# A change to a kernel

A Trainium2 kernel in raw Bass. Each change is traced through the code before it is run; then its result is given, and at the end why.

## The inputs

From the reference program:

~~~python
D_MODEL = 1024
BATCH = 1
SEQ = 256
DEPTH = 2
N_MIXERS = 2
CONV_WIDTH = 3
HEAD_DIM = 64
N_Q_HEADS = D_MODEL // HEAD_DIM
N_KV_HEADS = 4
GROUP = N_Q_HEADS // N_KV_HEADS
WINDOW = 128
BLOCK = 128
D_FF = ((8 * D_MODEL // 3 + 255) // 256) * 256
QKV_WIDTH = (N_Q_HEADS + 2 * N_KV_HEADS) * HEAD_DIM
N_CONV_LAYERS = (DEPTH + 1) // 2
N_ATTN_LAYERS = DEPTH // 2
EPS = 1e-6
A_Q_HEADS = 8
A_KV_HEADS = 2
A_BLOCK = 128
ROPE_THETA = 10000.0
B_HEADS = 8
GRID_W = 64
NA_MAX_KH = 8
NA_KW = 16
NA_QBLOCK_W = 16
NA_SPAN_W = 2 * NA_KW
A_Q_DIM = A_Q_HEADS * HEAD_DIM
A_KV_DIM = A_KV_HEADS * HEAD_DIM
B_DIM = B_HEADS * HEAD_DIM
ATTN_IN = A_Q_DIM + 2 * A_KV_DIM + 3 * B_DIM
ATTN_OUT = A_Q_DIM + B_DIM
SSM_D_INNER = 2 * D_MODEL
SSM_HEAD_DIM = 64
SSM_HEADS = SSM_D_INNER // SSM_HEAD_DIM
SSM_GROUPS = 8
SSM_STATE = 128
SSM_CONV = 5
SSM_CHUNK = 128
SSM_CONV_DIM = SSM_D_INNER + 2 * SSM_GROUPS * SSM_STATE
SSM_IN = SSM_D_INNER + SSM_CONV_DIM + 2 * SSM_HEADS
LN_EPS = 1e-5
def setup_inputs(seed=0):
    out = dict(first_inputs(seed))
    for name, value in second_inputs(seed + 1).items():
        if name != "x":
            out[name + "_2"] = value
    return out
def setup_inputs(seed=0):
    import zlib
    import numpy as np
    out = dict(_drawn_inputs(seed))
    spreads = {}
    factors = {'attn_q_gain': 4.981,
     'attn_k_gain': 4.91,
     'attn_sinks': 24.669,
     'attn_sink_2': 56.764,
     'attn_rpb_2': 6.652,
     'ssm_conv_b_2': 5.511,
     'ssm_D_2': 6.99,
     'ssm_norm_w_2': 3.208}
    for name, (base, spread) in spreads.items():
        noise = np.random.default_rng([zlib.crc32(name.encode()), seed]).standard_normal(out[name].shape)
        drawn = base * np.exp(spread * noise) if base else spread * noise
        out[name] = __import__('jax').numpy.asarray(drawn.astype(out[name].dtype))
    for name, factor in factors.items():
        out[name] = (out[name] * factor).astype(out[name].dtype)
    return out
~~~

## The kernel

This version passes the check below. Parts that the changes do not touch are left out, as marked.

~~~python
import math
from contextlib import ExitStack
import numpy as np
import concourse.bass as bass
from concourse import mybir
F32 = mybir.dt.float32
F32R = mybir.dt.float32r
ALU = mybir.AluOpType
ACT = mybir.ActivationFunctionType
AX = mybir.AxisListType.X
P = 128
T = 256
MT = T // P
D = 1024
KT = D // P
SLOTS = 3
CHUNK = 2048
WIDE = CHUNK // KT
EPS = 1e-6
# ... lines 20 to 29 left out
SSM_TAPS = 5
TOP = 3
ACC = 4
HEADS = (0, 2, 1, 3)
N_CHUNKS = 202
CONV, FFN0, SWA, FFN1, NA, MLP0, SSM, MLP1 = 0, 16, 49, 59, 92, 105, 137, 170
class Signal:
    def __init__(self, sem):
        self.sem, self.at, self.n, self.known = sem, {}, 0, False
    def up(self, *key):
        self.n += 1
        assert self.at.setdefault(key, self.n) == self.n, key
        return self.sem, 1
    def __call__(self, *key):
        return self.sem, self.at[key] if self.known else 1
# ... lines 45 to 50 left out
def spread(ap, *dims):
    return bass.AP(ap.tensor, ap.offset, [list(ap.ap[0]), *[list(d) for d in dims]])
def f32(ap):
    return ap.bitcast(F32)
def build(nc, A):
    ctx = ExitStack()
    with ctx:
        def sem(name):
            return ctx.enter_context(nc.semaphore(name))
        signals = []
        def signal(name):
            signals.append(Signal(sem(name)))
            return signals[-1]
        at = [(nc.sbuf_base + 31) // 32 * 32]
        def place(name, shape, dtype=F32, offset=None):
            if offset is None:
                offset = at[0]
                at[0] += (int(np.prod(shape[1:])) * 4 + 31) // 32 * 32
            return nc.alloc_sbuf_tensor_at(name, shape, dtype, offset=offset), offset
        raw = [place(f"raw{s}", [P, CHUNK])[0] for s in range(SLOTS)]
        whi = [place(f"whi{s}", [P, CHUNK], F32R)[0] for s in range(SLOTS)]
        wlo = [place(f"wlo{s}", [P, CHUNK], F32R)[0] for s in range(SLOTS)]
        x, _ = place("x", [P, MT, D])
        h, h_at = place("h", [P, MT, D])
        act, act_at = place("act", [P, 2, KT, T], F32R)
        acthi, actlo = act[:, 0, :, :], act[:, 1, :, :]
        mixhi, mixhi_at = place("mixhi", [P, 2 * KT, T], F32R)
        mixlo, mixlo_at = place("mixlo", [P, 2 * KT, T], F32R)
        hidhi, hid_at = place("hidhi", [P, 3, 2, T], F32R)
        hidlo, _ = place("hidlo", [P, 3, 2, T], F32R)
        table, table_at = place("table", [P, TAB_N])
        params, _ = place("params", [P, PAR_N])
        rows, _ = place("rows", [P, ROW_N])
        small, _ = place("small", [P, 896])
        lnrow, lnrow_at = place("lnrow", [P, 2, D])
        zero, zero_at = place("zero", [P, 256], F32R)
# ... lines 87 to 92 stand in the diff
        prod_sb, _ = place("prod_sb", [P, 2, 2 * T], offset=shared + 2048)
        low_sb, _ = place("low_sb", [P, 2, 2, T], offset=shared + 8192)
        sum_sb, _ = place("sum_sb", [P, 2, 2, T], offset=shared + 12288)
        qkv, _ = place("qkv", [P, MT, QKV2], offset=shared)
        q_t = (place("q_hi", [P, 8, T], F32R, offset=shared + 18432)[0], mixlo[:, 0:KT, :])
        k_t = (place("k_hi", [P, 6, T], F32R, offset=shared + 26624)[0], place("k_lo", [P, 6, T], F32R, offset=hid_at)[0])
        head_squares, _ = place("head_squares", [P, MT, 4 * HD], offset=hid_at + 8192)
        bias, _ = place("bias", [P, 2, 4, T], offset=lnrow_at)
        bias_more, _ = place("bias_more", [P, 2, 4, T], offset=mixlo_at + 8192)
        rpb_spare, _ = place("rpb_spare", [P, 4, T], offset=hid_at + 8192)
        probs, _ = place("probs", [P, 2, 4, T], offset=h_at)
        probs_ring = [probs[:, 0, :, :], probs[:, 1, :, :], place("probs_more", [P, 4, T], offset=shared + 32768)[0][:, :, :]]
        probs_t, _ = place("probs_t", [P, 2, 2, 4, P], offset=mixhi_at + 8192)
        y, _ = place("ssm_y", [P, MT, SSM_INNER], offset=shared)
        z, _ = place("z", [P, 2, MT, 4 * P], offset=shared + 16384)
        ssm_small, _ = place("ssm_small", [P, 5, 128], offset=shared + 24576)
        bc_t, _ = place("bc_t", [P, 4, T], offset=mixhi_at)
        xs_t, _ = place("xs_t", [P, 2, 4, T], offset=mixhi_at + 4096)
        gram_all, _ = place("gram_all", [P, 2, 2 * T], offset=mixhi_at + 12288)
        xs, _ = place("xs", [P, 2, MT, 4 * P], offset=mixlo_at)
        xdec, _ = place("xdec", [P, 2, 4, HD], offset=mixlo_at + 10240)
        skipped, _ = place("skipped", [P, 2, 4, HD], offset=mixlo_at + 12288)
        carried, _ = place("carried", [P, 2, 4, HD], offset=mixlo_at + 14336)
        taps, _ = place("ssm_taps", [P, 2, 2, T], offset=hid_at)
        window, _ = place("ssm_window", [P, 2, 2, T + 4], offset=hid_at + 4096)
        decay, _ = place("decay", [P, 2, 2, 4 * P], offset=h_at)
        weight, _ = place("weight", [P, 2, 4, P], offset=table_at + 4 * TAB["dist"])
        exp_parts, _ = place("exp_parts", [P, 4, 4, 4, 8], F32R, offset=table_at + 4 * TAB["dist"])
# ... lines 121 to 131 left out
        def scratch(n):
            small_at[0] += n
            return small[:, small_at[0] - n:small_at[0]]
        minus_half = small[:, 0:64]
        ident = table[:, TAB["ident"]:TAB["ident"] + P]
        le, ge, gt, lt = (table[:, TAB[n]:TAB[n] + P] for n in ("le", "ge", "gt", "lt"))
        def bank2(b):
            return ps[:, b, :].rearrange("p (a n) -> p a n", a=2)
        def w8(t):
            return t[:, :].rearrange("p (k n) -> p k n", k=KT)
        def w4(t):
# ... lines 143 to 148 stand in the diff
        RMS, LN = ("conv", "ffn0", "swa"), ("na", "mlp0", "ssm", "mlp1")
        stats = {}
        for name, pieces in PIECES.items():
            if name in RMS:
# ... lines 153 to 160 stand in the diff
        mean = {n: scratch(MT) for n in (5, 6, 7, 8)}
        rms = {n: scratch(MT) for n in (0, 1, 2, 3, 5, 6, 7, 8)}
        head_total, head_mean, head_rms = ([scratch(MT * 4) for _ in range(6)] for _ in range(3))
        negated = scratch(24)
        rows_of = {st: [scratch(4 * 6) for _ in range(2)] for st in ("swa", "na")}
        rate = scratch(64)
        exp_seen = scratch(1)
# ... lines 168 to 173 stand in the diff
        rpb_landed = sem("rpb_landed")
        out_landed = sem("out_landed")
        multiplied, part, turned = signal("multiplied"), signal("part_multiplied"), signal("acts_turned")
        heads_turned, scored, probs_turned, mixed = (signal(n) for n in ("heads_turned", "scored", "probs_turned", "mixed"))
        dt_turned, xs_turned, bordered = (signal(n) for n in ("dt_turned", "xs_turned", "bordered"))
        gram, cum_summed, crossed, inner, y_turned = (signal(n) for n in ("gram", "cum_summed", "crossed", "inner", "y_turned"))
        parts_turned = signal("parts_turned")
        rounded, squared, act_hi = (signal(n) for n in ("chunk_rounded", "squared", "act_hi"))
# ... lines 182 to 188 left out
        split_by_vector, split_by_pool = signal("chunk_split"), signal("chunk_split_by_pool")
        added, stat, summed, scaled = (signal(n) for n in ("added", "stat", "summed", "scaled"))
        joined = signal("joined")
        act_lo, u_made, tap, conv_gated, mix_lo = (signal(n) for n in ("act_lo", "u_made", "tap", "conv_gated", "mix_lo"))
        prod, hid_lo, head_summed, head_normed, qk_lo = (
            signal(n) for n in ("prod", "hid_lo", "head_summed", "head_normed", "qk_lo"))
        biased, weigh_step, topped, normed, out_lo = (signal(n) for n in ("biased", "weigh_step", "topped", "normed", "out_lo"))
        near_biased, rope_step, roped, dt_step = (signal(n) for n in ("near_biased", "rope_step", "roped", "dt_step"))
# ... lines 197 to 203 stand in the diff
        xdec_made, skip_made, y_gated, y_scaled = (
            signal(n) for n in ("xdec_made", "skip_made", "y_gated", "y_scaled"))
        TURN_SECOND = {n: {(1, 1): (0,), (2, 0): (1,)} for n in (1, 3)} | {n: {(2, 0): (0,), (2, 1): (1,)} for n in (5, 7)}
# ... lines 207 to 284 left out
        def item(n):
            return n // MT, n % MT
        def sp_program(e):
# ... lines 288 to 298 stand in the diff
            def half_rows(c, w, n):
                a_ = w4(raw[c % SLOTS])
                b_ = w.rearrange("(k p) n -> p k n", p=P)[:, 4 * (n % 2):4 * (n % 2) + 4, 512 * (n // 2):512 * (n // 2) + 512]
                load(c, [(a_[:, 2 * k:2 * k + 2, :], b_[:, 2 * k:2 * k + 2, :]) for k in range(2)])
            def down(c, w, t):
                a_ = w2(raw[c % SLOTS])
# ... lines 305 to 357 left out
            for m in range(MT):
                for j in range(2):
                    e.wait_ge(*scaled(8, m, j))
                    e.dma_start(A["out"][0, m * P:(m + 1) * P, 512 * j:512 * j + 512], x[:, m, 512 * j:512 * j + 512]).then_inc(out_landed, 16)
            for landed in const_landed:
                e.wait_ge(landed, 16)
            e.wait_ge(out_landed, 16 * 2 * MT)
        def pe_program(e):
# ... lines 366 to 369 left out
            def keep_warm(n):
                for _ in range(n):
                    e.matmul(ps[:, TOP, 0:T], zero[:, 0:P], zero[:, :], start=True, stop=True)
            def feature_products(s, ks=range(KT), fs=range(2)):
                hi, lo = w8(whi[s]), w8(wlo[s])
                for f in fs:
                    out, cols = ps[:, s, f * T:(f + 1) * T], slice(f * P, (f + 1) * P)
# ... lines 377 to 427 left out
            def wide_chunk(c, i):
# ... lines 429 to 431 left out
                e.wait_ge(*rounded(c))
                wide_rounded(s, b)
                e.wait_ge(*split(c))
                wide_low(s, b).then_inc(*multiplied.up(c))
# ... lines 436 to 443 stand in the diff
                            e.matmul(bank2(f), hi[:, k, f * P:(f + 1) * P], act[:, :, k, :], start=k == 0, stop=False,
                                     skip_group_check=True)
                e.wait_ge(*split(CONV))
                wide_low(CONV, 0).then_inc(*multiplied.up(CONV))
                free[0] = free[1] = joined(CONV)
            def token_chunk(c, bank=None, between=()):
# ... lines 450 to 453 left out
                token_products(s, acthi, actlo, bank_of(b), 0)
                for work in between:
# ... lines 456 to 471 stand in the diff
                    if n == 4:
                        e.wait_ge(*added("ffn1", m, j))
                    else:
                        e.wait_ge(*scaled(n, m, j))
                    for k in range(4):
                        last = e.transpose(turn_bank(m, j)[:, k * P:(k + 1) * P], src[:, m, (4 * j + k) * P:(4 * j + k + 1) * P], ident)
                    last.then_inc(*turned.up(n, m, j))
            def first_wide_chunks(n, c):
                banks = [up_bank(c + i, i) for i in range(3)]
                for i in range(3):
# ... lines 482 to 484 left out
                    e.wait_ge(*rounded(c + i))
                    if i == 0:
                        for j in range(2):
                            e.wait_ge(*act_lo(n, 0, j))
# ... lines 489 to 494 left out
                for i in range(3):
                    s, b = (c + i) % SLOTS, banks[i]
                    for j in range(2):
                        if i == 0:
                            e.wait_ge(*act_lo(n, 1, j))
# ... lines 500 to 504 left out
            def first_token_chunks(n, c):
# ... lines 506 to 508 left out
                for j in range(2):
                    e.wait_ge(*act_lo(n, 0, j))
# ... lines 511 to 514 left out
                e.wait_ge(*rounded(c + 1))
# ... lines 516 to 519 left out
                for j in range(2):
                    e.wait_ge(*act_lo(n, 1, j))
# ... lines 522 to 791 left out
            def na():
# ... lines 793 to 798 left out
                cols = lambda c0: [lambda m: qkv[:, m, c0:c0 + P], lambda m: qkv[:, m, c0 + P:c0 + 2 * P]]
# ... lines 800 to 820 left out
            def ssm():
# ... lines 822 to 1005 left out
                out_products(1, 0, 1, range(4, KT)).then_inc(*multiplied.up(ssm_out(1, 0)))
                out_products(1, 1, 0, range(4, KT)).then_inc(*part.up("ssm", 0, 1))
# ... lines 1008 to 1011 left out
                out_products(1, 1, 1, range(4, KT)).then_inc(*multiplied.up(ssm_out(1, 1)))
# ... lines 1013 to 1016 left out
                turn_tile(7, 0, (1,))
                out_products(1, 3, 1, range(4, KT)).then_inc(*multiplied.up(ssm_out(1, 3)))
# ... lines 1019 to 1030 stand in the diff
            ffn("ffn1", FFN1, 3)
            na()
            mlp("mlp0", MLP0, 5)
            ssm()
            mlp("mlp1", MLP1, 7)
        def act_program(e):
            def hi(c):
# ... lines 1038 to 1044 stand in the diff
            def square(st, m, piece):
                if st not in RMS:
                    return
                n = D // PIECES[st]
                cols, at_ = slice(piece * n, (piece + 1) * n), m * (PIECES[st] + 1) + piece
                e.wait_ge(*added(st, m, piece))
# ... lines 1051 to 1062 stand in the diff
                    e.activation(acthi[:, 4 * j:4 * j + 4, m * P:(m + 1) * P],
                                 turn_bank(m, j).rearrange("p (k n) -> p k n", k=4), ACT.Copy).then_inc(*act_hi.up(n, m, j))
            def next_stage(n, st, c, projected=False):
# ... lines 1066 to 1082 left out
            def load_rows(n, *vs):
                if n in (2, 6, 8):
                    e.wait_ge(*scaled(n - 1, 1, 1))
                for k, v in enumerate(vs):
                    e.dma_start(lnrow[:, k, :], v.rearrange("(a d) -> a d", a=1).to_broadcast([P, D])).then_inc(rows_landed[n], 16)
            def copy_low(c, i, before):
# ... lines 1089 to 1092 left out
                e.activation(low_sb[:, i % 2, :, :], ps[:, b:b + 2, T:2 * T], ACT.Copy).then_inc(*low_copied.up(c))
            def conv(c0):
                for j in range(4):
                    c = c0 + 3 * j
                    hi(c + 2)
# ... lines 1098 to 1103 stand in the diff
                    e.activation(mixhi[:, 2 * j:2 * j + 2, :], y_sb[:, :, :], ACT.Copy).then_inc(*mix_hi.up(j))
            def project(st, c0, norm):
                if st == "conv":
# ... lines 1107 to 1109 left out
            def ffn(st, c0):
                last = D_FF // 256 - 1
                for t in range(last + 1):
                    for q in range(2):
# ... lines 1114 to 1124 left out
                        e.activation(hidhi[:, t % 3, q, :], prod_sb[:, q, 0:T], ACT.Copy).then_inc(*hid_hi.up(st, t, q))
# ... lines 1126 to 1129 left out
            def mlp(st, c0):
                last = D_FF2 // 256 - 1
                for t in range(last + 1):
# ... lines 1133 to 1141 left out
                    e.activation(hidhi[:, t % 3, :, :], prod_sb[:, 0, :].rearrange("p (a n) -> p a n", a=2),
                                 ACT.Copy).then_inc(*hid_hi.up(st, t, 0))
# ... lines 1144 to 1147 left out
            def turn_heads(st, key, b, dest, n, gain=None):
                e.wait_ge(*heads_turned(st, key))
                e.activation(dest[0][:, n:n + 2, :], bank2(b), ACT.Copy,
                             scale=column(gain, 0) if gain else 1.0).then_inc(*qk_hi.up(st, key))
            def attend(st):
# ... lines 1153 to 1166 left out
                def turn(n):
# ... lines 1168 to 1171 left out
                    e.activation(probs_t[:, par, 0:g["nk"], :, :].rearrange("p k u n -> p k (u n)"), ps[:, 4:4 + g["nk"], :],
                                 ACT.Copy).then_inc(*probs_copied.up(st, n))
# ... lines 1174 to 1290 left out
            def ssm():
# ... lines 1292 to 1314 left out
                        w = column("ssm_conv_w", 2 * 32 + first_tile + f)
# ... lines 1316 to 1382 left out
                def turn_y(half, k):
                    b, c = turn_place(half, k)
                    e.wait_ge(*y_turned(half, turned_with(half, k)))
                    e.activation((acthi, mixhi)[half][:, k, :], ps[:, b, c:c + T], ACT.Copy,
                                 scale=column("ssm_norm", KT * half + k)).then_inc(*y_hi.up(half, k))
# ... lines 1388 to 1481 left out
                load_rows(7, A["ln1_g_2"][1], A["ln1_b_2"][1])
                for k in range(4, KT):
                    turn_y(1, k)
# ... lines 1485 to 1505 stand in the diff
            ffn("ffn0", FFN0)
            swa(SWA)
            ffn("ffn1", FFN1)
            na(NA)
            load_rows(6, A["ln2_g_2"][0], A["ln2_b_2"][0])
# ... lines 1511 to 1514 left out
        def dve_program(e):
            def lo(c):
                if c >= N_CHUNKS:
                    return
                s = c % SLOTS
                e.wait_ge(*rounded(c))
                e.tensor_tensor(wlo[s][:, :], raw[s][:, :], f32(whi[s][:, :]), ALU.subtract).then_inc(*split_by_vector.up(c))
            def add(st, src, m, piece):
                n = D // PIECES[st]
                v, at_ = x[:, m, piece * n:(piece + 1) * n], m * PIECES[st] + piece
                if st in LN:
                    e.scalar_tensor_tensor(out=v, in0=v, scalar=ALPHA, in1=src, op0=ALU.mult, op1=ALU.add).then_inc(*added.up(st, m, piece))
                    e.wait_ge(*added(st, m, piece))
# ... lines 1528 to 1560 stand in the diff
                if n < 4:
                    e.wait_ge(*squared(st, m, PIECES[st] - 1))
                    e.wait_ge(*eps_set(st))
                    width = PIECES[st] + 1
                    e.tensor_reduce(mean_square[n][:, m:m + 1], stats[st][:, m * width:(m + 1) * width], AX,
                                    ALU.add).then_inc(*summed.up(n, m))
                    if m == 0:
                        e.wait_ge(rows_landed[n], 16)
                    e.wait_ge(*rms_made(n, m))
                    for j in range(2):
                        cols = slice(512 * j, 512 * j + 512)
                        e.scalar_tensor_tensor(out=h[:, m, cols], in0=x[:, m, cols], scalar=r, in1=lnrow[:, 0, cols],
                                               op0=ALU.mult, op1=ALU.mult).then_inc(*scaled.up(n, m, j))
                else:
                    width = 6 * PIECES[st]
                    e.wait_ge(*stat(st, m, PIECES[st] - 1))
                    e.bn_aggr(mean_var[n][:, 2 * m:2 * m + 2], stats[st][:, m * width:(m + 1) * width]).then_inc(*averaged.up(n, m))
                    e.wait_ge(*averaged(n, m))
                    e.tensor_scalar(mean[n][:, m:m + 1], mean_var[n][:, 2 * m + 1:2 * m + 2], LN_EPS, None, ALU.add).then_inc(*summed.up(n, m))
                    e.wait_ge(*summed(n, m))
                    if m == 0:
                        e.wait_ge(rows_landed[n], 32)
                    halves = [x[:, m, 512 * j:512 * j + 512] for j in range(2)]
# ... lines 1584 to 1587 left out
                    e.wait_ge(*rms_made(n, m))
                    for j, v in enumerate(halves):
                        e.wait_ge(*centred(n, m, j))
                        e.scalar_tensor_tensor(out=v, in0=v, scalar=r, in1=lnrow[:, 1, 512 * j:512 * j + 512],
                                               op0=ALU.mult, op1=ALU.add).then_inc(*scaled.up(n, m, j))
            def make_acts(n, m, js=(0, 1)):
                for j in js:
                    e.wait_ge(*act_hi(n, m, j))
                    e.tensor_tensor(actlo[:, 4 * j:4 * j + 4, m * P:(m + 1) * P], turn_bank(m, j).rearrange("p (k n) -> p k n", k=4),
                                    f32(acthi[:, 4 * j:4 * j + 4, m * P:(m + 1) * P]), ALU.subtract).then_inc(*act_lo.up(n, m, j))
# ... lines 1598 to 1619 left out
            def conv(c0):
                for j in range(4):
                    c = c0 + 3 * j
                    lo(c + 2)
                    join(c, 3 * j)
                    lo(c + 3)
# ... lines 1626 to 1648 stand in the diff
                                    ALU.subtract).then_inc(*mix_lo.up(j))
            def join(c, i):
                b = up_bank(c, i)
                e.wait_ge(*low_copied(c))
                e.tensor_tensor(sum_sb[:, i % 2, :, :], ps[:, b:b + 2, 0:T], low_sb[:, i % 2, :, :], ALU.add).then_inc(*joined.up(c))
# ... lines 1654 to 1674 left out
            def ffn(st, c0):
                last = D_FF // 256 - 1
                for t in range(last + 1):
                    for q in range(2):
# ... lines 1679 to 1689 left out
                        e.tensor_tensor(hidlo[:, t % 3, q, :], prod_sb[:, q, 0:T], f32(hidhi[:, t % 3, q, :]),
                                        ALU.subtract).then_inc(*hid_lo.up(st, t, q))
# ... lines 1692 to 1695 left out
            def mlp(st, c0):
                last = D_FF2 // 256 - 1
                product = prod_sb[:, 0, :].rearrange("p (a n) -> p a n", a=2)
                for t in range(last + 1):
# ... lines 1700 to 1711 left out
                    e.tensor_tensor(hidlo[:, t % 3, :, :], product, f32(hidhi[:, t % 3, :, :]), ALU.subtract).then_inc(*hid_lo.up(st, t, 0))
# ... lines 1713 to 1717 left out
            def turn_heads(st, key, b, dest, n, gain=None):
                e.wait_ge(*qk_hi(st, key))
                e.scalar_tensor_tensor(out=dest[1][:, n:n + 2, :], in0=bank2(b), scalar=column(gain, 0) if gain else 1.0,
                                       in1=f32(dest[0][:, n:n + 2, :]), op0=ALU.mult, op1=ALU.subtract).then_inc(*qk_lo.up(st, key))
# ... lines 1722 to 1915 left out
            def ssm():
# ... lines 1917 to 1965 left out
                            w = column("ssm_conv_w", t * 32 + first_tile + f)
# ... lines 1967 to 1982 left out
                    e.tensor_copy(part(2), less).then_inc(*parts_step.up("rounded"))
# ... lines 1984 to 2090 left out
                def sum_tile(m, pieces=(0, 1, 2, 3)):
                    for n in pieces:
                        if n % 2 == 0:
                            if m == 0:
                                e.wait_ge(*part("ssm", 0, n + 1))
                            else:
# ... lines 2097 to 2104 stand in the diff
            swa(SWA)
            ffn("ffn1", FFN1)
            na(NA)
# ... lines 2108 to 2110 left out
        def pool_program(e):
            def rsqrt(key, total, n, count, eps, mean_, out):
                e.tensor_scalar(mean_, total, 1.0 / n, eps, ALU.mult, ALU.add).then_inc(*mean_made.up(*key))
                e.wait_ge(*mean_made(*key))
                e.tensor_tensor(out, mean_, minus_half[:, 0:count], ALU.pow).then_inc(*rms_made.up(*key))
            def rms_norm(n):
                for m in range(MT):
                    e.wait_ge(*summed(n, m))
                    e.tensor_tensor(rms[n][:, m:m + 1], mean_square[n][:, m:m + 1], minus_half[:, 0:1], ALU.pow).then_inc(*rms_made.up(n, m))
            def lo(c):
                s = c % SLOTS
                e.wait_ge(*rounded(c))
                e.tensor_tensor(wlo[s][:, :], raw[s][:, :], f32(whi[s][:, :]), ALU.subtract).then_inc(*split_by_pool.up(c))
            def layer_norm(n):
                for m in range(MT):
                    e.wait_ge(*summed(n, m))
                    e.tensor_tensor(rms[n][:, m:m + 1], mean[n][:, m:m + 1], minus_half[:, 0:1], ALU.pow).then_inc(*rms_made.up(n, m))
                    if m == 0 and n in POOL_SPLITS:
                        e.wait_ge(*scaled(n, 0, 1))
                        lo(POOL_SPLITS[n])
            def ssm():
                def prepare(n):
                    (g, m), par = item(n), n % 2
                    src, c = (0, 32) if m == 1 else (1, 96)
# ... lines 2135 to 2151 left out
                def norm_pair(G):
                    e.wait_ge(*y_squared(4 * G + 3))
                    rsqrt(("pair", G), totals[:, 4 * G:4 * G + 4], 4 * HD, 4, 1e-5, pair_mean[G], pair_rms[G])
                    e.wait_ge(*rms_made("pair", G))
# ... lines 2156 to 2159 left out
                e.wait_ge(*act_lo(6, 1, 1))
                e.memset(window[:, :, :, :], 0.0).then_inc(*edges_cleared.up())
# ... lines 2162 to 2177 left out
                    gate_y(12 + k)
                norm_pair(3)
            e.memset(f32(zero[:, :]), 0.0).then_inc(*zeroed.up())
# ... lines 2181 to 2192 stand in the diff
            e.tensor_scalar(negated, rows[:, 0:24], -1.0, None, ALU.mult).then_inc(*sinks_negated.up())
            def head_rate(n):
                e.wait_ge(*head_summed(n))
                rsqrt(("head", n), head_total[n], HD, MT * 4, EPS, head_mean[n], head_rms[n])
# ... lines 2197 to 2203 left out
                    last = e.tensor_scalar(bias[:, n % 2, w, 0:nk], table[:, TAB["dist"] + m * T:TAB["dist"] + m * T + nk],
                                           -slope / SCALE, None, ALU.mult)
                last.then_inc(*bias_made.up(n))
            e.wait_ge(const_landed[TABLE_IN], 16)
            e.wait_ge(*scaled(2, 1, 1))
# ... lines 2209 to 2222 left out
            e.wait_ge(*scaled(3, 1, 1))
            rpb = A["rpb"]
            (sh, _), (sr, _), _ = rpb.ap
            for n in (1, 2, 3, 0):
# ... lines 2227 to 2229 left out
                for head in range(4 * g, 4 * g + 4):
                    for rr in range(2):
                        src = bass.AP(rpb.tensor, head * sh + (7 - 2 * m - rr) * sr, [[1, 64], [sr, 4], [1, 64]])
                        dst = rpb_mirrored(m, g)[64 * rr:64 * rr + 64, HEADS.index(head % 4), :]
                        e.dma_start(dst.rearrange("p (a n) -> p a n", a=4), src).then_inc(rpb_landed, 16)
# ... lines 2235 to 2260 left out
def spans(sizes):
    out, n = {}, 0
    for name, size in sizes:
# ... lines 2264 to 2272 stand in the diff
def shape_tables():
    t = np.arange(T)
    a, b = np.arange(P)[:, None], np.arange(P)[None, :]
    out = np.zeros((P, TAB_N), np.float32)
    def put(name, v):
        out[:, TAB[name]:TAB[name] + v.shape[1]] = v
# ... lines 2279 to 2285 left out
    dist = (t[:, None] - t[None, :]).astype(np.float32)
# ... lines 2287 to 2292 left out
    half = HD // 2
# ... lines 2294 to 2308 left out
def kernel(**inputs):
    import concourse.bacc as bacc
    from concourse.bass_utils import run_bass_kernel_spmd
    get = {k: np.asarray(v) for k, v in inputs.items()}
    def by_feature(v):
# ... lines 2314 to 2321 stand in the diff
                                     get["ssm_A_log_2"][0].reshape(-1), get["ssm_D_2"][0]])[None, :]
    rpb = get["attn_rpb_2"][0]
    arrays["rpb"] = np.ascontiguousarray(np.pad(rpb, ((0, 0), (0, 0), (48, 48)))[:, :, ::-1])
    nc = bacc.Bacc("TRN2", target_bir_lowering=False, num_devices=1)
    A = {name: nc.dram_tensor(f"in_{name}", a.shape, mybir.dt.from_np(a.dtype), kind="ExternalInput").ap()
         for name, a in arrays.items()}
    A["out"] = nc.dram_tensor("out", get["x"].shape, F32, kind="ExternalOutput").ap()
# ... lines 2329 to 2331 left out
~~~

## The check

Each version is built for the chip and then run in the instruction-level simulator with its race detector on. The run must end, and the outputs must be finite and agree with the reference within bounds. A version can fail by a data race, a semaphore race, a deadlock, NaN or inf, wrong values, a read of memory that it has not written, or a refusal by the build. The simulator fills memory that was never written with NaN and refuses most reads of bytes that still belong to an earlier tile.

## Change 1, to the kernel above

~~~diff
--- before.py
+++ after.py
@@ -87,6 +87,7 @@
         shared = at[0]
         ps = ctx.enter_context(nc.psum_tensor("ps", [P, 8, 512], F32))
         b_sb, _ = place("conv_b", [P, 2, T], offset=shared)
+        token_rate, _ = place("token_rate", [P, 2, T], offset=hid_at)
         u_sb, _ = place("conv_u", [P, 2, T + 2], offset=shared + 2048)
         y_sb, _ = place("conv_y", [P, 2, T], offset=shared + 2048 + 2112)
         gate_sb, _ = place("gate_sb", [P, 2, T], offset=shared)
@@ -143,6 +144,8 @@
             return t[:, :].rearrange("p (k n) -> p k n", k=KT // 2)
         def w2(t):
             return t[:, :].rearrange("p (k n) -> p k n", k=2)
+        def first_gain(k):
+            return table[:, TAB["gain"] + k:TAB["gain"] + k + 1]
         def column(name, k):
             return params[:, PAR[name] + k:PAR[name] + k + 1]
         PIECES = {"conv": 2, "ffn0": 2, "swa": 2, "ffn1": 2, "na": 2, "mlp0": 2, "ssm": 4, "mlp1": 2}
@@ -153,8 +156,7 @@
                 stats[name] = scratch(MT * (pieces + 1))
             elif name in LN:
                 stats[name] = scratch(MT * pieces * 6)
-        stats["in"] = scratch(5)
-        IN_PARTS = (slice(0, 2), slice(2, 5))
+        stats["in"] = scratch(2 * MT)
         NORM_OF = ["in", "conv", "ffn0", "swa", "ffn1", "na", "mlp0", "ssm", "mlp1"]
         mean_square = {n: scratch(MT) for n in (0, 1, 2, 3)}
         mean_var = {n: scratch(2 * MT) for n in range(5, 9)}
@@ -168,6 +170,7 @@
         totals = scratch(16)
         pair_mean, pair_rms = ([scratch(4) for _ in range(4)] for _ in range(2))
         raw_landed = [sem(f"raw_landed{s}") for s in range(SLOTS)]
+        first_landed = [sem(f"first_landed{n}") for n in range(2)]
         const_landed = [sem(f"const_landed{n}") for n in range(6)]
         X_IN, IDENT_IN, PARAMS_IN, TABLE_IN, ROWS_IN = (0, 1), 2, 3, 4, 5
         rows_landed = {n: sem(f"rows_landed{n}") for n in (1, 2, 3, 5, 6, 7, 8)}
@@ -197,7 +200,9 @@
         ssm_tap, edge_scaled, parts_step, rows_made = (signal(n) for n in ("ssm_tap", "edge_scaled", "parts_step", "rows_made"))
         decays_added, made, carry, summed_y, y_lo = (signal(n) for n in ("decays_added", "made", "carry", "summed_y", "y_lo"))
         averaged, centred = signal("averaged"), signal("centred")
-        eps_set, in_squared = signal("eps_set"), signal("in_squared")
+        eps_set, first_rounded = signal("eps_set"), signal("first_rounded")
+        rates_turned, rate_copied, rate_squared, u_scaled, y_rated = (
+            signal(n) for n in ("rates_turned", "rate_copied", "rate_squared", "u_scaled", "y_rated"))
         zeroed, halved, mean_made, rms_made = (signal(n) for n in ("zeroed", "halved", "mean_made", "rms_made"))
         cleared, sinks_negated, bias_made, edges_cleared = (
             signal(n) for n in ("u_cleared", "sinks_negated", "bias_made", "edges_cleared"))
@@ -288,11 +293,11 @@
             e.dma_start(x[:, 0, :], A["x"][0, 0:P, :]).then_inc(const_landed[X_IN[0]], 16)
             def load(c, halves):
                 if c == 1:
-                    e.wait_ge(raw_landed[0], 32)
+                    e.wait_ge(first_landed[0], 16)
                 if c >= SLOTS:
                     e.wait_ge(*split(c - SLOTS))
-                for dst, src in halves:
-                    e.dma_start(dst, src).then_inc(raw_landed[c % SLOTS], 16)
+                for n, (dst, src) in enumerate(halves):
+                    e.dma_start(dst, src).then_inc(raw_landed[c % SLOTS] if c else first_landed[n], 16)
             def columns(c, w, first):
                 a_, b_ = w8(raw[c % SLOTS]), w.rearrange("(k p) n -> p k n", p=P)[:, :, first:first + WIDE]
                 load(c, [(a_[:, 0:4, :], b_[:, 0:4, :]), (a_[:, 4:8, :], b_[:, 4:8, :])])
@@ -436,8 +441,11 @@
                 free[b] = free[b + 1] = joined(c)
             def first_chunk():
                 hi = w8(whi[CONV])
-                e.wait_ge(*rounded(CONV))
                 for p in range(4):
+                    if p == 0:
+                        e.wait_ge(*first_rounded())
+                    if p == 2:
+                        e.wait_ge(*rounded(CONV))
                     e.wait_ge(*act_lo(0, p))
                     for f in range(2):
                         for k in (2 * p, 2 * p + 1):
@@ -456,16 +464,19 @@
                     work()
                 token_products(s, acthi, actlo, bank_of(b), 1, opens=False).then_inc(*multiplied.up(c))
             def turn_input():
-                keep_warm(24)
                 for m in range(MT):
-                    for b in range(4):
-                        if b % 2 == 0:
-                            e.wait_ge(*scaled(0, m, b // 2))
-                        for k in (2 * b, 2 * b + 1):
-                            last = e.transpose(ps[:, ACC + b, (k % 2) * T + m * P:(k % 2) * T + (m + 1) * P],
-                                               h[:, m, k * P:(k + 1) * P], ident)
-                        if m:
-                            last.then_inc(*turned.up(0, b))
+                    e.wait_ge(const_landed[X_IN[m]], 16)
+                for k in range(KT):
+                    for m in range(MT):
+                        last = e.transpose(ps[:, ACC + k // 2, (k % 2) * T + m * P:(k % 2) * T + (m + 1) * P],
+                                           x[:, m, k * P:(k + 1) * P], ident)
+                    if k % 2:
+                        last.then_inc(*turned.up(0, k // 2))
+            def turn_rates():
+                for m in range(MT):
+                    e.wait_ge(*rms_made(0, m))
+                    last = e.transpose(ps[:, ACC, m * P:(m + 1) * P], spread(rms[0][:, m:], [0, P]), ident)
+                last.then_inc(*rates_turned.up())
             def turn_tile(n, m, js=(0, 1)):
                 src = h if n in (1, 2, 3) else x
                 for j in js:
@@ -1019,12 +1030,14 @@
                 free[0] = free[1] = added("ssm", 1, 1)
                 free[2], free[3] = added("ssm", 0, 3), added("ssm", 1, 3)
             e.wait_ge(*zeroed())
-            keep_warm(24)
+            keep_warm(20)
             e.wait_ge(const_landed[IDENT_IN], 16)
             turn_input()
             first_chunk()
             for n in range(1, 12):
                 wide_chunk(CONV + n, n)
+                if n == 1:
+                    turn_rates()
             project("conv", CONV + 12, 1, lambda p: mix_lo(p))
             ffn("ffn0", FFN0, 1)
             swa()
@@ -1038,7 +1051,7 @@
                 if c >= N_CHUNKS:
                     return
                 s = c % SLOTS
-                e.wait_ge(raw_landed[s], 32 * (c // SLOTS + 1))
+                e.wait_ge(raw_landed[s], 32 * (c // SLOTS + (s != 0)))
                 if c >= SLOTS:
                     e.wait_ge(*multiplied(c - SLOTS))
                 e.activation(whi[s][:, :], raw[s][:, :], ACT.Copy).then_inc(*rounded.up(c))
@@ -1051,12 +1064,17 @@
                 e.activation(h[:, m, cols], x[:, m, cols], ACT.Square, scale=1.0 / math.sqrt(D),
                              accum_out=stats[st][:, at_:at_ + 1]).then_inc(*squared.up(st, m, piece))
             def make_input_acts():
-                e.wait_ge(const_landed[PARAMS_IN], 16)
                 for b in range(4):
                     e.wait_ge(*turned(0, b))
                     for k in (2 * b, 2 * b + 1):
                         e.activation(acthi[:, k, :], bank2(ACC + b)[:, k % 2, :], ACT.Copy,
-                                     scale=column("norm_mixer0", k)).then_inc(*act_hi.up(0, k))
+                                     scale=first_gain(k)).then_inc(*act_hi.up(0, k))
+                e.wait_ge(first_landed[1], 16)
+                e.activation(whi[CONV][:, CHUNK // 2:], raw[CONV][:, CHUNK // 2:], ACT.Copy).then_inc(*rounded.up(CONV))
+            def square_input():
+                for m in range(MT):
+                    e.activation(h[:, m, :], x[:, m, :], ACT.Square, scale=1.0 / math.sqrt(D),
+                                 accum_out=stats["in"][:, 2 * m:2 * m + 1]).then_inc(*squared.up("in", m, 0))
             def make_acts(n, m):
                 for j in range(2):
                     e.wait_ge(*turned(n, m, j))
@@ -1098,6 +1116,9 @@
                     copy_low(c, 3 * j, c - 2 if j else None)
                     hi(c + 3)
                     copy_low(c + 1, 3 * j + 1, c - 1 if j else None)
+                    if j == 0:
+                        e.wait_ge(*rates_turned())
+                        e.activation(token_rate[:, 0, :], ps[:, ACC, 0:T], ACT.Copy).then_inc(*rate_copied.up())
                     hi(c + 4)
                     copy_low(c + 2, 3 * j + 2, c)
                     e.wait_ge(*conv_gated(j))
@@ -1485,21 +1506,16 @@
                 for n in (1, 2):
                     hi(ssm_out(1, n) + 2)
                 next_stage(7, "ssm", MLP1)
+            e.dma_start(table[:, 0:P + KT], A["table"][:, 0:P + KT]).then_inc(const_landed[IDENT_IN], 16)
             e.dma_start(x[:, 1, :], A["x"][0, P:T, :]).then_inc(const_landed[X_IN[1]], 16)
-            e.dma_start(table[:, 0:P], A["table"][:, 0:P]).then_inc(const_landed[IDENT_IN], 16)
             e.dma_start(params[:, :], A["params"]).then_inc(const_landed[PARAMS_IN], 16)
-            for m in range(MT):
-                n = (D, D // 2)[m]
-                e.wait_ge(const_landed[X_IN[m]], 16)
-                e.activation(h[:, m, 0:n], x[:, m, 0:n], ACT.Square, scale=1.0 / math.sqrt(D),
-                             accum_out=stats["in"][:, 2 * m:2 * m + 1]).then_inc(*squared.up("in", m, 0))
-            hi(0)
             make_input_acts()
             hi(1)
+            square_input()
             e.wait_ge(*act_lo(0, 3))
             load_rows(1, A["norm_ffn"][0])
             conv(CONV)
-            e.dma_start(table[:, P:], A["table"][:, P:]).then_inc(const_landed[TABLE_IN], 16)
+            e.dma_start(table[:, P + KT:], A["table"][:, P + KT:]).then_inc(const_landed[TABLE_IN], 16)
             e.dma_start(rows[:, :], A["rows"].to_broadcast([P, ROW_N])).then_inc(const_landed[ROWS_IN], 16)
             project("conv", CONV + 12, 1)
             load_rows(2, A["norm_mixer"][1])
@@ -1528,33 +1544,26 @@
                     e.bn_stats(stats[st][:, 6 * at_:6 * at_ + 6], v).then_inc(*stat.up(st, m, piece))
                 else:
                     e.tensor_tensor(v, src, v, ALU.add).then_inc(*added.up(st, m, piece))
-            def input_norm():
-                def mean(m):
-                    e.wait_ge(*squared("in", m, 0))
-                    if m:
-                        e.wait_ge(*in_squared())
-                    else:
-                        e.wait_ge(*eps_set("in"))
-                    e.tensor_reduce(mean_square[0][:, m:m + 1], stats["in"][:, IN_PARTS[m]], AX, ALU.add).then_inc(*summed.up(0, m))
-                e.wait_ge(const_landed[X_IN[1]], 16)
-                half = x[:, 1, 512:D]
-                e.tensor_tensor_reduce(out=h[:, 1, 512:D], in0=half, in1=half, scale=1.0 / D, scalar=0.0, op0=ALU.mult, op1=ALU.add,
-                                       accum_out=stats["in"][:, 3:4]).then_inc(*in_squared.up())
-                mean(0)
-                mean(1)
-                for m in range(MT):
-                    e.wait_ge(*rms_made(0, m))
-                    for j in range(2):
-                        cols = slice(512 * j, 512 * j + 512)
-                        e.tensor_scalar(h[:, m, cols], x[:, m, cols], rms[0][:, m:m + 1], None, ALU.mult).then_inc(*scaled.up(0, m, j))
+            def split_input():
                 for b in range(4):
                     e.wait_ge(*act_hi(0, 2 * b + 1))
                     for k in (2 * b, 2 * b + 1):
-                        last = e.scalar_tensor_tensor(
-                            out=actlo[:, k, :], in0=bank2(ACC + b)[:, k % 2, :], scalar=column("norm_mixer0", k),
-                            in1=f32(acthi[:, k, :]), op0=ALU.mult, op1=ALU.subtract)
+                        last = e.scalar_tensor_tensor(out=actlo[:, k, :], in0=bank2(ACC + b)[:, k % 2, :], scalar=first_gain(k),
+                                                      in1=f32(acthi[:, k, :]), op0=ALU.mult, op1=ALU.subtract)
                     last.then_inc(*act_lo.up(0, b))
-                lo(0)
+                for n, ready in enumerate((first_rounded(), rounded(CONV))):
+                    half = slice(n * CHUNK // 2, (n + 1) * CHUNK // 2)
+                    e.wait_ge(*ready)
+                    last = e.tensor_tensor(wlo[CONV][:, half], raw[CONV][:, half], f32(whi[CONV][:, half]), ALU.subtract)
+                last.then_inc(*split_by_vector.up(CONV))
+            def mean_input():
+                for m in range(MT):
+                    e.wait_ge(*squared("in", m, 0))
+                    if m == 0:
+                        e.wait_ge(*eps_set("in"))
+                    e.tensor_reduce(mean_square[0][:, m:m + 1], stats["in"][:, 2 * m:2 * m + 2], AX, ALU.add).then_inc(*summed.up(0, m))
+            def over_tiles(n):
+                return spread(token_rate[:, n, :], [0, 2], [1, T])
             def scale(n, m):
                 st = NORM_OF[n]
                 r = rms[n][:, m:m + 1]
@@ -1626,23 +1635,34 @@
                     if j == 0:
                         e.wait_ge(*cleared())
                     join(c + 1, 3 * j + 1)
+                    if j == 0:
+                        e.wait_ge(const_landed[PARAMS_IN], 16)
+                        e.wait_ge(*rate_copied())
+                        e.tensor_tensor(token_rate[:, 1, :], token_rate[:, 0, :], token_rate[:, 0, :], ALU.mult).then_inc(*rate_squared.up())
                     e.wait_ge(*joined(c + 1))
                     e.tensor_tensor(u_sb[:, :, 2:T + 2], sum_sb[:, (j + 1) % 2, :, :], sum_sb[:, j % 2, :, :], ALU.mult).then_inc(*u_made.up(j))
+                    if j == 0:
+                        e.wait_ge(*rate_squared())
+                    e.wait_ge(*u_made(j))
+                    e.tensor_tensor(u_sb[:, :, 2:T + 2], u_sb[:, :, 2:T + 2], over_tiles(1), ALU.mult).then_inc(*u_scaled.up(j))
                     for n in range(3):
                         for f in range(2):
                             w = column("conv_w", (2 - n) * KT + 2 * j + f)
                             src = u_sb[:, f, 2 - n:2 - n + T]
                             if n == 0:
                                 if f == 0:
-                                    e.wait_ge(*u_made(j))
+                                    e.wait_ge(*u_scaled(j))
                                 e.tensor_scalar(y_sb[:, f, :], src, w, None, ALU.mult).then_inc(*tap.up(j, n, f))
                             else:
                                 e.wait_ge(*tap(j, n - 1, f))
                                 e.scalar_tensor_tensor(out=y_sb[:, f, :], in0=src, scalar=w, in1=y_sb[:, f, :],
                                                        op0=ALU.mult, op1=ALU.add).then_inc(*tap.up(j, n, f))
+                    e.wait_ge(*tap(j, 2, 1))
+                    e.tensor_tensor(y_sb[:, :, :], y_sb[:, :, :], over_tiles(0), ALU.mult).then_inc(*y_rated.up(j))
                     lo(c + 4)
                     join(c + 2, 3 * j + 2)
                     e.wait_ge(*joined(c + 2))
+                    e.wait_ge(*y_rated(j))
                     e.tensor_tensor(y_sb[:, :, :], sum_sb[:, j % 2, :, :], y_sb[:, :, :], ALU.mult).then_inc(*conv_gated.up(j))
                     e.wait_ge(*mix_hi(j))
                     e.tensor_tensor(mixlo[:, 2 * j:2 * j + 2, :], y_sb[:, :, :], f32(mixhi[:, 2 * j:2 * j + 2, :]),
@@ -2097,8 +2117,9 @@
                                 e.wait_ge(*multiplied(ssm_out(1, n + 1)))
                         add("ssm", out_place(n, m), m, n)
                 next_stage(7, MLP1, sum_tile)
-            input_norm()
+            split_input()
             lo(1)
+            mean_input()
             conv(CONV)
             project("conv", CONV + 12, 1)
             ffn("ffn0", FFN0)
@@ -2181,12 +2202,12 @@
             e.memset(minus_half, -0.5).then_inc(*halved.up())
             for st in RMS:
                 e.memset(spread(stats[st][:, PIECES[st]:], [PIECES[st] + 1, MT], [1, 1]), EPS).then_inc(*eps_set.up(st))
-            for parts in IN_PARTS:
-                last = e.memset(stats["in"][:, parts.stop - 1:parts.stop], EPS)
-            last.then_inc(*eps_set.up("in"))
+            e.memset(spread(stats["in"][:, 1:], [2, MT], [1, 1]), EPS).then_inc(*eps_set.up("in"))
+            e.memset(u_sb[:, :, :], 0.0).then_inc(*cleared.up())
+            e.wait_ge(first_landed[0], 16)
+            e.tensor_copy(whi[CONV][:, 0:CHUNK // 2], raw[CONV][:, 0:CHUNK // 2]).then_inc(*first_rounded.up())
             e.wait_ge(*halved())
             rms_norm(0)
-            e.memset(u_sb[:, :, :], 0.0).then_inc(*cleared.up())
             rms_norm(1)
             rms_norm(2)
             e.wait_ge(const_landed[ROWS_IN], 16)
@@ -2264,9 +2285,9 @@
         out[name] = n
         n += size
     return out, n
-TAB, TAB_N = spans([("ident", P), ("le", P), ("ge", P), ("gt", P), ("lt", P), ("dist", 2 * T), ("window", 2 * T),
+TAB, TAB_N = spans([("ident", P), ("gain", KT), ("le", P), ("ge", P), ("gt", P), ("lt", P), ("dist", 2 * T), ("window", 2 * T),
                     ("near", 2 * T), ("cos", 2 * HD), ("sin", 2 * HD)])
-PAR, PAR_N = spans([("norm_mixer0", KT), ("conv_w", 3 * KT), ("q_gain", 1), ("k_gain", 1), ("ssm_conv_w", SSM_TAPS * 32),
+PAR, PAR_N = spans([("conv_w", 3 * KT), ("q_gain", 1), ("k_gain", 1), ("ssm_conv_w", SSM_TAPS * 32),
                     ("ssm_conv_b", 32), ("ssm_norm", 16), ("sum_head", 8), ("less_head", 8),
                     ("sum_of_pair", 4), ("less_of_pair", 4)])
 ROW, ROW_N = spans([("sinks1", 16), ("sinks2", 8), ("dt_bias", 64), ("a_log", 64), ("skip", 32)])
@@ -2314,8 +2335,9 @@
         return v.reshape(-1, P).T
     arrays = {name: np.ascontiguousarray(get[name]) for name in _WEIGHTS}
     arrays["table"] = shape_tables()
+    arrays["table"][:, TAB["gain"]:TAB["gain"] + KT] = by_feature(get["norm_mixer"][0])
     arrays["params"] = np.ascontiguousarray(np.concatenate([
-        by_feature(get["norm_mixer"][0]), by_feature(get["conv_w"][0]), by_feature(np.tile(get["attn_q_gain"][0], 2)),
+        by_feature(get["conv_w"][0]), by_feature(np.tile(get["attn_q_gain"][0], 2)),
         by_feature(np.tile(get["attn_k_gain"][0], 2)), by_feature(get["ssm_conv_w_2"][0]),
         by_feature(get["ssm_conv_b_2"][0]), by_feature(get["ssm_norm_w_2"][0]), head_columns()], 1))
     arrays["rows"] = np.concatenate([get["attn_sinks"][0], get["attn_sink_2"][0], get["ssm_dt_bias_2"][0],
~~~

### Trace

1. Hunks in order.
- `token_rate` [P,2,T] F32 (2 KiB) is placed at `hid_at`, over `hidhi`.
- `first_gain(k)` reads `table` at `TAB["gain"]`.
- `stats["in"]` goes from 5 columns to 4, and `IN_PARTS` goes.
- `first_landed` adds two semaphores; six signals are added and `in_squared` goes.
- SP: chunk 0's two halves increment `first_landed[0]` and `[1]`; chunk 1 waits on `first_landed[0]`.
- PE: `first_chunk` waits in halves, `turn_input` transposes `x`, and `turn_rates` writes bank 4.
- ACT: `hi` has new counts; `make_input_acts` scales by gain and rounds the second half of `whi[0]`. `square_input` fills `h` and `stats["in"]`, and the rate copy reads bank 4.
- DVE: `split_input`, `mean_input` and the rate multiplications in `conv` are new.
- Pool: the `u_sb` memset moves up, and a copy makes the first half of `whi[0]`.
- Host: `gain` moves from `params` to `table`, and the table DMAs are cut at P+KT.

2. Layout. `TAB` grows by 8 floats and `PAR` shrinks by 8, so the net is 0 bytes. `stats["in"]` shrinks, and `token_rate` overlays existing bytes. `TAB["dist"]` becomes 5*128+8=648, giving byte 2592 = 81*32, so `weight` and `exp_parts` stay aligned and still cover `dist` plus `window` (4096 bytes). The host writes `arrays["table"][:, TAB["gain"]:...]` with `by_feature`, so column k holds features k*128+p, as `first_gain(k)` needs.

3. Who loads `ident` and `gain`? ACT issues `table[:, 0:P + KT]` on `IDENT_IN`. PE waits `const_landed[IDENT_IN]` before `turn_input`, ACT waits `turned(0, b)` before reading `first_gain`, and DVE waits `act_hi`. The chain reaches every reader. The rest, `table[:, P + KT:]`, begins at `le`, so no column is lost.

4. Semaphore counts for slot 0. Chunk 0 leaves `raw_landed[0]` at 0. Chunk 3 adds 32, and `hi(3)` waits 32*(1+0)=32; chunk 6 waits 64. Slot 1: chunk 1 waits 32*(0+1)=32, chunk 4 waits 64. `hi(0)` is removed, so the zero threshold is never used. Each `first_landed` gets one DMA of 16, and every wait is for the full 16, as the Trainium skill's page on DMA bandwidth and descriptors requires.

5. Are the halves the right bytes? `w8` is (k n) with WIDE=256, so k 0..3 are elements 0..1023 = `CHUNK // 2`. Pool waits `first_landed[0]` and writes `whi[CONV][:, 0:1024]`; ACT waits `first_landed[1]` and writes the rest. PE at p=0,1 uses k 0..3 after `first_rounded`; at p=2 it waits `rounded(CONV)` for k 4..7. Pool's copy is SBUF to SBUF into an F32R tile, and `lo` on Pool already writes F32R tiles.

6. Reuse of slot 0. `split_input` waits `first_rounded()` and `rounded(CONV)`, then raises `split_by_vector` on its second subtraction; the first is ahead of it in DVE's FIFO. SP's load of chunk 3 waits `split(0)`, which follows Pool's and ACT's raw reads. `hi(3)` waits `multiplied(0)`, itself after PE's `split(CONV)` wait, so no reader of `whi[0]` remains.

7. Input transposes. PE waits both `X_IN`, then k=0: bank 4 columns 0 and 128; k=1: 256 and 384, then `turned(0,0)`; k=7 ends in bank 7 with `turned(0,3)`. ACT reads bank 4+b after that, and DVE reads it after `act_hi(0, 2 * b + 1)`, so no two engines share a bank. ACT's `square_input` reads `x` with no X_IN wait of its own, but its `turned` waits stand behind PE's two.

8. Statistics. Pool's memset with `[2, MT], [1, 1]` from column 1 sets columns 1 and 3 to EPS. ACT accumulates into 0 and 2. DVE reduces 0:2 and 2:4 after `squared` and `eps_set("in")`; the result is mean square plus EPS. Pool's `rms_norm(0)` waits `halved` and `summed(0, m)`.

9. Could the new waits form a cycle? PE passes chunk 1, then waits `rms_made(0,1)`. That needs DVE `mean_input`, after `lo(1)`, which needs ACT `hi(1)`; `square_input` comes next on ACT and needs nothing later. ACT's wait on `rates_turned` comes after `copy_low(c + 1)`, and chunk 1's products need `split(1)`, already made by `lo(1)`. DVE waits `rate_copied` after `join(c + 1)`, whose `low_copied` precedes the rate copy on ACT. No cycle appears.

10. `turn_rates` operand: `spread(rms[0][:, m:], [0, P])` is [P,P] with step 0. Transposed against `ident` it gives out[i,j]=rms[j] in every partition. For m=0,1 it fills bank 4 columns 0:128 and 128:256, and ACT copies 0:256. Earlier readers of bank 4 ended before `act_lo(0,0)`, on which `first_chunk` waited.

11. Could PE write bank 4 again before ACT's copy? `join` takes chunk 2's bank from `up_bank`, which is left out. Chunk 0 uses banks 0 and 1. If `up_bank(2, 2)` named bank 4, no printed wait would hold it for `rate_copied`, and the copy could read products. The printed lines do not show this, so the point stays open. The next bank-4 writes of `project` follow `mix_lo`, which is after `rate_copied` on DVE.

12. Algebra. Without the norm the chunk sums lack factor r[t]. `u` is the product of two, so it needs r²; `token_rate[:,1]` is that square. `over_tiles(1)` is [P,2,T] with step 0 over f and is applied to columns 2:T+2, leaving the zero pad. The taps then mix correctly scaled tokens. The third chunk lacks r[t], supplied by `over_tiles(0)` on `y_sb`. The factors match.

13. DVE ordering for j=0, 1, 3. At j=0 it waits `rate_copied`, then `rate_squared`, `u_made`, `u_scaled` before the first tap. `y_rated` waits `tap(j, 2, 1)`, whose count exceeds `tap(j, 2, 0)`. `conv_gated` waits `y_rated(j)`. At j=1 to 3 both rates are already complete. Overwriting `y_sb` on the next trip follows `mix_hi(j)`.

14. Removed waits. ACT no longer waits `PARAMS_IN`; DVE does at j=0 before `column("conv_w")`, and ACT's later reads follow `conv_gated`. `scaled(0, ...)` is no longer raised, and no printed line waits for it.

15. `token_rate` and `u_sb` lifetimes. The last `token_rate` read is `y_rated(3)`; ACT's `hidhi` writes in ffn0 take `prod_sb`, DVE's later product. The early `u_sb` memset starts at shared+2048 before any use there, and DVE still waits `cleared()`.

16. Weighing: no printed line gives a fault. The riskiest new access is bank 4 in `turn_rates`, closed on the earlier side by `e.wait_ge(*act_lo(0, p))` and on the later side by `rate_copied` before `project`. The hidden `up_bank` leaves a possible data race as the main remaining risk. The forecast is that the version will pass.

Verdict before the run: it passes the check (chance of passing: 82 in 100).

### Result

The version passed the check. It also gave the right result on a Trainium2 chip.

## Why change 1 passed

A near version failed with a data race:

~~~text
PsumBankConflict: PSUM bank conflict (core 0): DVE READ(ps) and the earlier Activation READ(ps) both use PSUM bank 4, partitions 0-31, and nothing orders them: the earlier instruction is Activation instruction #5 and engine DVE is only synchronized with Activation instructions through #4.
Prior Instruction I-745 : ACT Activation out=[dt.float32r@act_60_set+256:[[4096, 128], [1, 256]]] in=[dt.float32@ps_set+2304:[[4096, 128], [1, 256]], 0, dt.float32@table_65_set+129:[[2440, 128], [1, 1]], 0] func=ActivationFunctionType.Copy  update:S[act_hi]++1
[cut]
~~~

From that version to this one:

~~~diff
--- before.py
+++ after.py
@@ -1547,6 +1547,6 @@
             def split_input():
                 for b in range(4):
+                    e.wait_ge(*act_hi(0, 2 * b + 1))
                     for k in (2 * b, 2 * b + 1):
-                        e.wait_ge(*act_hi(0, k))
                         last = e.scalar_tensor_tensor(out=actlo[:, k, :], in0=bank2(ACC + b)[:, k % 2, :], scalar=first_gain(k),
                                                       in1=f32(acthi[:, k, :]), op0=ALU.mult, op1=ALU.subtract)
~~~

The place that could most easily have broken is the sharing of banks 4 to 7 by ACT and DVE at the start. `make_input_acts` reads `bank2(ACC + b)` twice per b, for k = 2b and 2b + 1, and `split_input` reads the same bank. The passing version waits `e.wait_ge(*act_hi(0, 2 * b + 1))` before either DVE read, so both ACT reads of the bank are complete.

The near version waited `act_hi(0, k)` inside the k loop. For even k that covers only ACT's first read of the bank. The message fits k = 0: `ps_set+2304` is bank 4 (4*512 = 2048) plus 256, and `act_60_set+256` with gain column `table_65_set+129` is k = 1. DVE was synchronized through ACT instruction #4 while the k = 1 read is #5. The columns differ, yet the bank and partitions are the same.

The rule comes from the message and from the Trainium skill's page on PSUM: two engines may not access one bank and quadrant at the same time, read against read included. By that page the near version could raise `PSUM_COLLISION` on a chip if the two reads overlap in time; that is not run.

The other new bank-4 use is ordered where printed: `turn_rates` follows `first_chunk`, whose `act_lo(0, p)` waits follow DVE's reads.

The trace in hindsight. The forecast was right. Step 7 decided it: "DVE reads it after `act_hi(0, 2 * b + 1)`, so no two engines share a bank". That is the line the near version lacked, though step 16 ranked `turn_rates` as riskier. Step 11's doubt rested on the left-out `up_bank`; the pass with the race detector settles it for the simulator, and the chip result was right too. Step 15 leaned on left-out lines for how `prod_sb` is made in ffn0. The counts recompute: slot 0 waits 32 and 64 for chunks 3 and 6, `dist` starts at 2592 bytes, and half a chunk is 1024 elements.

To carry over. When two engines read one PSUM bank in pieces, check that the second engine waits for the first engine's last access to that bank, and not merely for the piece it needs.
